# A change to a kernel

A Trainium2 kernel in Tile for eight cores. Each change is traced through the code before it is run; then its result is given, and at the end why.

## The inputs

From the reference program:

~~~python
D_MODEL = 1024
BATCH = 1
SEQ = 1024
DEPTH = 1
SB_HEADS = 8
SB_HEAD_DIM = 64
SB_WIDTH = SB_HEADS * SB_HEAD_DIM
Q_BLOCK = 128
HG_HEADS = 4
HG_KEY_DIM = 128
HG_VAL_DIM = 128
HG_KEY_WIDTH = HG_HEADS * HG_KEY_DIM
HG_WIDTH = HG_HEADS * HG_VAL_DIM
HG_CHUNK = 64
MIX_WIDTH = SB_WIDTH + HG_WIDTH
FFN_HIDDEN = -(-8 * D_MODEL // (3 * 256)) * 256
IN_SIZES = (SB_WIDTH, SB_WIDTH, SB_WIDTH, HG_KEY_WIDTH, HG_KEY_WIDTH,
            HG_WIDTH, HG_WIDTH, D_MODEL, D_MODEL)
IN_WIDTH = sum(IN_SIZES)
EPS = 1e-6
kernel_name = "stickbreaking_hgrn2_gated_hybrid_block"
_drawn_inputs = setup_float32
def setup_float32(seed: int = 0) -> dict:
    key = jax.random.key(0)
    ks = jax.random.split(key, 13)
    n = jax.random.normal
    f32 = jnp.float32
    return {
        "x": n(ks[0], (BATCH, SEQ, D_MODEL), f32),
        "norm1_g": 1.0 + 0.02 * n(ks[1], (DEPTH, D_MODEL), f32),
        "w_in": n(ks[2], (DEPTH, D_MODEL, IN_WIDTH), f32) * D_MODEL ** -0.5,
        "q_norm_g": 1.0 + 0.02 * n(ks[3], (DEPTH, SB_HEAD_DIM), f32),
        "k_norm_g": 1.0 + 0.02 * n(ks[4], (DEPTH, SB_HEAD_DIM), f32),
        "lb_table": 0.5 * n(ks[5], (DEPTH + 1, HG_KEY_WIDTH), f32),
        "hg_norm_g": 1.0 + 0.02 * n(ks[6], (DEPTH, HG_VAL_DIM), f32),
        "w_branch": n(ks[7], (DEPTH, MIX_WIDTH, D_MODEL), f32) * SB_WIDTH ** -0.5,
        "w_out": n(ks[8], (DEPTH, D_MODEL, D_MODEL), f32) * D_MODEL ** -0.5,
        "norm2_g": 1.0 + 0.02 * n(ks[9], (DEPTH, D_MODEL), f32),
        "w_ffn_gate": n(ks[10], (DEPTH, D_MODEL, FFN_HIDDEN), f32) * D_MODEL ** -0.5,
        "w_ffn_up": n(ks[11], (DEPTH, D_MODEL, FFN_HIDDEN), f32) * D_MODEL ** -0.5,
        "w_ffn_down": n(ks[12], (DEPTH, FFN_HIDDEN, D_MODEL), f32) * FFN_HIDDEN ** -0.5,
    }
def setup_float32(seed=0):
    import zlib
    import numpy as np
    out = dict(_drawn_inputs(seed))
    spreads = {}
    factors = {'norm1_g': 3.997,
     'q_norm_g': 23.23,
     'k_norm_g': 32.13,
     'lb_table': 2.899,
     'hg_norm_g': 8.0,
     'norm2_g': 12.999}
    for name, (base, spread) in spreads.items():
        noise = np.random.default_rng([zlib.crc32(name.encode()), seed]).standard_normal(out[name].shape)
        drawn = base * np.exp(spread * noise) if base else spread * noise
        out[name] = __import__('jax').numpy.asarray(drawn.astype(out[name].dtype))
    for name, factor in factors.items():
        out[name] = (out[name] * factor).astype(out[name].dtype)
    return out
def setup_inputs():
    return {k: jnp.asarray(v).astype(jnp.bfloat16) for k, v in setup_float32(0).items()}
~~~

## The kernel

This version passes the check below.

~~~python
import numpy as np
from contextlib import ExitStack
import concourse.bass as bass
import concourse.tile as tile
from concourse import mybir
F32 = mybir.dt.float32
F16 = mybir.dt.float16
BF = mybir.dt.bfloat16
U8 = mybir.dt.uint8
AF = mybir.ActivationFunctionType
OP = mybir.AluOpType
AX = mybir.AxisListType
G8 = [list(range(8))]
EPS = 1e-6
HID = 2816
def input_shard_spec():
    return {}
def _consts():
    i = np.arange(128)
    ident = np.eye(128, dtype=np.float16)
    lstrict = (i[:, None] > i[None, :]).astype(np.float16)
    ones = np.ones((128, 128), np.float16)
    f16 = np.stack([ident, lstrict, ones], axis=1)
    masks = []
    for lv in range(8):
        if lv == 0:
            m = i[:, None] == i[None, :]
        else:
            c = 1 << (lv - 1)
            same = (i[:, None] // (2 * c)) == (i[None, :] // (2 * c))
            m = same & ((i[:, None] // c) % 2 == 0) & ((i[None, :] // c) % 2 == 1)
        masks.append(m)
    u8 = np.stack(masks, axis=1).astype(np.uint8)
    return f16, u8
def kernel(tc, ins, outs):
    nc = tc.nc
    out = outs[0]
    V, S, P, T, D = nc.vector, nc.scalar, nc.gpsimd, nc.tensor, nc.sync
    pid = D.partition_id()
    h = pid // 2
    cf16, cu8 = _consts()
    cf_d = nc.inline_tensor(cf16, name="c_f16")
    cu_d = nc.inline_tensor(cu8, name="c_u8")
    par = np.arange(8) % 2
    par_d = nc.inline_tensor(np.stack([1 - par, par], axis=1).astype(np.float32), name="c_par")
    vh4 = (V.partition_id() % 2) * 4
    spid = S.partition_id()
    sh4 = (spid % 2) * 4
    sbase = (sh4, 4 - sh4)
    dh = (pid % 2) * 512
    dbase = (dh, 512 - dh)
    x_in = ins["x"][0]
    w_in = ins["w_in"][0].rearrange("(k p) n -> p k n", p=128)
    w_br = ins["w_branch"][0].rearrange("(k p) n -> p k n", p=128)
    w_o = ins["w_out"][0].rearrange("(k p) n -> p k n", p=128)
    w_g = ins["w_ffn_gate"][0].rearrange("(k p) n -> p k n", p=128)
    w_u = ins["w_ffn_up"][0].rearrange("(k p) n -> p k n", p=128)
    w_d = ins["w_ffn_down"][0].rearrange("(k p) n -> p k n", p=128)
    NPRE = 3
    with ExitStack() as top:
        pp = top.enter_context(tc.sbuf_pool(name="persist", bufs=1))
        ps = top.enter_context(tc.psum_pool(name="ps", bufs=1))
        def mm(shape=(128, 512), dt=F32):
            return ps.tile(list(shape), dt, name="mm", tag="mm", bufs=3)
        def hgp(shape=(128, 4, 128), dt=F32):
            return ps.tile(list(shape), dt, name="hgp", tag="hgp", bufs=2)
        def tp(shape, dt):
            return ps.tile(list(shape), dt, name="tp", tag="tp", bufs=1)
        def acc(shape):
            return ps.tile(list(shape), F32, name="acc", tag="acc", bufs=2)
        cf = pp.tile([128, 3, 128], F16, name="cf")
        cm = pp.tile([128, 8, 128], U8, name="cm")
        ident, lstrict, ones = cf[:, 0, :], cf[:, 1, :], cf[:, 2, :]
        identb = pp.tile([128, 128], BF, name="identb")
        nhalf = pp.tile([128, 16], F32, name="nhalf")
        V.memset(nhalf[:], -0.5)
        wz = pp.tile([128, 512], BF, name="wz")
        V.memset(wz[:], 0.0)
        wt = pp.tile([128, 16], F32, name="wt")
        S.activation(wt[:], nhalf[:], AF.Tanh)
        wp = acc([128, 512])
        for i in range(14):
            T.matmul(wp[:], lhsT=wz[:, 0:128], rhs=wz[:], start=True, stop=True)
        xown = pp.tile([128, 1024], BF, name="xown")
        wbr = pp.tile([128, 8, 1024], BF, name="wbr")
        wo = pp.tile([128, 8, 1024], BF, name="wo")
        osend = pp.tile([128, 8, 64], BF, name="osend")
        orecv = pp.tile([128, 8, 64], BF, name="orecv")
        xs = pp.tile([128, 8, 3, 128], F16, name="xs")
        xr = pp.tile([128, 8, 3, 128], F16, name="xr")
        Es = pp.tile([128, 128], BF, name="Es")
        Er = pp.tile([128, 8, 128], BF, name="Er")
        Ein = pp.tile([128, 1, 128], BF, name="Ein")
        msk = pp.tile([128, 2], F32, name="msk")
        scr = pp.tile([1, 64], BF, name="scr")
        vecs = pp.tile([128, 24], BF, name="vecs")
        vecf = pp.tile([128, 32], F32, name="vecf")
        ngb = pp.tile([128, 128], BF, name="ngb")
        wgt = [pp.tile([128, 8, 512], BF, name=f"wgt{c}", tag=f"wgt{c}") for c in range(NPRE)]
        wup = [pp.tile([128, 8, 512], BF, name=f"wup{c}", tag=f"wup{c}") for c in range(NPRE)]
        def rms_pow(dst, ssq, n, width):
            V.tensor_scalar(dst, ssq, 1.0 / n, EPS, op0=OP.mult, op1=OP.add)
            return P.tensor_tensor(out=dst, in0=dst, in1=nhalf[:, 0:width], op=OP.pow)
        with tc.sbuf_pool(name="early", bufs=1) as pe, tc.sbuf_pool(name="ph1", bufs=1) as p1, tc.sbuf_pool(name="work", bufs=2) as wk:
            wtok = pe.tile([128, 8, 192], BF, name="wtok")
            wqf = pe.tile([128, 8, 256], BF, name="wqf")
            wig = pe.tile([128, 8, 256], BF, name="wig")
            wgs = pe.tile([128, 8, 256], BF, name="wgs")
            xr_ = [p1.tile([128, 8, 512], BF, name=f"xr{hf}", tag=f"xr{hf}") for hf in range(2)]
            S.dma_start(out=vecs[:, 0:8], in_=ins["norm1_g"][0].rearrange("(k p) -> p k", p=128))
            S.dma_start(out=wqf[:, :, 128:256], in_=w_in[:, :, bass.ds(2048 + (spid // 2) * 128, 128)])
            S.dma_start(out=cf[:], in_=cf_d[:])
            S.dma_start(out=wqf[:, :, 0:128], in_=w_in[:, :, bass.ds(1536 + (spid // 2) * 128, 128)])
            for j, base in enumerate((0, 512, 1024)):
                S.dma_start(out=wtok[:, :, j * 64:(j + 1) * 64], in_=w_in[:, :, bass.ds(base + spid * 64, 64)])
            for sl in range(2):
                for kq in range(2):
                    D.dma_start(out=xr_[sl][:, 4 * kq:4 * kq + 4, :], in_=x_in[bass.ds(dbase[sl], 512), kq * 512:kq * 512 + 512], transpose=True)
            for r in range(2):
                D.dma_start(out=vecs[:, 19 + r:20 + r], in_=ins["lb_table"][r, bass.ds(h * 128, 128)].rearrange("(p o) -> p o", o=1))
            for hf in range(2):
                D.dma_start(out=vecs[64 * hf:64 * hf + 64, 16:17], in_=ins["q_norm_g"][0].rearrange("(p o) -> p o", o=1))
                D.dma_start(out=vecs[64 * hf:64 * hf + 64, 17:18], in_=ins["k_norm_g"][0].rearrange("(p o) -> p o", o=1))
            D.dma_start(out=cm[:], in_=cu_d[:])
            D.dma_start(out=msk[:], in_=par_d[bass.ds(pid, 1), :].to_broadcast([128, 2]))
            for j, base in enumerate((2560, 3072)):
                D.dma_start(out=wig[:, :, j * 128:(j + 1) * 128], in_=w_in[:, :, bass.ds(base + h * 128, 128)])
            for j, base in enumerate((3584, 4608)):
                D.dma_start(out=wgs[:, :, j * 128:(j + 1) * 128], in_=w_in[:, :, bass.ds(base + pid * 128, 128)])
            D.dma_start(out=ngb[:], in_=ins["hg_norm_g"][0:1, :].to_broadcast([128, 128]))
            D.dma_start(out=vecs[:, 8:16], in_=ins["norm2_g"][0].rearrange("(k p) -> p k", p=128))
            D.dma_start(out=xown[:], in_=x_in[bass.ds(pid * 128, 128), :])
            bulk = [(wbr[:, 0:4], w_br[:, 0:4]), (wbr[:, 4:8], w_br[:, 4:8]), (wo[:, 0:4], w_o[:, 0:4]), (wo[:, 4:8], w_o[:, 4:8])]
            for c in range(NPRE):
                bulk += [(wgt[c][:], w_g[:, :, 512 * c:512 * c + 512]), (wup[c][:], w_u[:, :, 512 * c:512 * c + 512])]
            tick = None
            for i, (dst, src) in enumerate(bulk[:-2]):
                if tick is None:
                    D.dma_start(out=dst, in_=src)
                else:
                    with tc.issue_after(tick.ins):
                        D.dma_start(out=dst, in_=src)
                if i >= 1:
                    prev = bulk[i - 1][0]
                    tick = D.dma_start(out=scr[0:1, 2 * i:2 * i + 2], in_=prev[0:1, 0, 0:2])
            g1, g2 = vecf[:, 0:8], vecf[:, 8:16]
            V.tensor_copy(g1, vecs[:, 0:8])
            xT = pe.tile([128, 2, 8, 512], BF, name="xT")
            rstd = p1.tile([128, 8], F32, name="rstd")
            rb = pe.tile([128, 2, 512], F32, name="rb")
            pw_ = []
            def xprep(hf):
                for k in range(8):
                    V.tensor_scalar(xT[:, hf, k, :], xr_[hf][:, k, :], g1[:, k:k + 1], None, op0=OP.mult)
            def stats(hf):
                sq = pe.tile([128, 8, 512], BF, name="sq", tag="sq")
                for q in range(4):
                    xs_ = xr_[hf][:, 2 * q:2 * q + 2, :]
                    if q % 2 == 0:
                        S.activation(sq[:, 2 * q:2 * q + 2, :], xs_, AF.Square)
                    else:
                        V.tensor_tensor(out=sq[:, 2 * q:2 * q + 2, :], in0=xs_, in1=xs_, op=OP.mult)
                pss = tp((128, 512), F32)
                for k in range(8):
                    if hf == 0:
                        T.matmul(wp[:], lhsT=wz[:, 0:128], rhs=wz[:], start=True, stop=True)
                    for b in range(4):
                        T.matmul(pss[:, b:b + 1], lhsT=sq[:, k, b * 128:(b + 1) * 128], rhs=ones[:, 0:1],
                                 start=b == 0 and k == 0, stop=b == 3 and k == 7)
                pw_.append(rms_pow(rstd[:, 4 * hf:4 * hf + 4], pss[:, 0:4], 1024, 4))
                dg = pe.tile([128, 4, 128], F16, name="dg", tag="dg")
                for b in range(4):
                    V.tensor_scalar(dg[:, b, :], ident, rstd[:, 4 * hf + b:4 * hf + b + 1], None, op0=OP.mult)
                prb = tp((128, 512), F32)
                T.matmul(prb[:], lhsT=ones, rhs=dg[:].rearrange("p b f -> p (b f)"), start=True, stop=True)
                S.activation(rb[:, hf, :], prb[:], AF.Copy)
            omlb = vecf[:, 22:24]
            def lbprep():
                V.tensor_copy(vecf[:, 19:21], vecs[:, 19:21])
                lt = vecf[:, 24:25]
                V.tensor_tensor(out=lt, in0=vecf[:, 20:21], in1=vecf[:, 19:20], op=OP.subtract)
                S.activation(lt, lt, AF.Tanh, scale=0.5)
                V.tensor_scalar(vecf[:, 22:23], lt, 0.25, 0.25, op0=OP.mult, op1=OP.add)
                V.tensor_scalar(vecf[:, 23:24], vecf[:, 22:23], -1.0, None, op0=OP.mult)
                V.tensor_scalar(vecf[:, 25:26], vecf[:, 22:23], -1.0, 1.0, op0=OP.mult, op1=OP.add)
            fT = p1.tile([128, 512], F32, name="fT")
            Kd = p1.tile([128, 512], F16, name="Kd")
            Qd = p1.tile([128, 512], F16, name="Qd")
            ig = p1.tile([128, 4, 256], F16, name="ig")
            last_th = []
            def fq():
                hl, nhl, omh = vecf[:, 22:23], vecf[:, 23:24], vecf[:, 25:26]
                pf = mm()
                for k in range(8):
                    T.matmul(pf[:], lhsT=wqf[:, k, 128:256], rhs=xT[:, 0, k, :], start=k == 0, stop=k == 7)
                pq = mm()
                for k in range(8):
                    T.matmul(pq[:], lhsT=wqf[:, k, 0:128], rhs=xT[:, 0, k, :], start=k == 0, stop=k == 7)
                fin = pe.tile([128, 512], F32, name="fin", tag="fin")
                qsg = pe.tile([128, 512], F32, name="qsg", tag="qsg")
                qraw = pe.tile([128, 512], F32, name="qraw", tag="qraw")
                rbo = rb[:, 0, :]
                V.tensor_tensor(out=fin[:], in0=pf[:], in1=rbo, op=OP.mult)
                S.activation(fin[:], fin[:], AF.Tanh, scale=0.5)
                V.tensor_tensor(out=qraw[:], in0=pq[:], in1=rbo, op=OP.mult)
                last_th.append(S.activation(qsg[:], qraw[:], AF.Tanh, scale=0.5))
                S.activation(Kd[:], fin[:], AF.Identity, scale=nhl, bias=hl)
                V.scalar_tensor_tensor(Qd[:], qsg[:], 1.0, qraw[:], op0=OP.add, op1=OP.mult)
                V.tensor_scalar(fT[:], fin[:], hl, omh, op0=OP.mult, op1=OP.add)
            def igproj():
                for jj in range(2):
                    pt = acc((128, 2, 256))
                    for j in range(2):
                        for k in range(8):
                            T.matmul(pt[:, j, :], lhsT=xT[:, 0, k, (2 * jj + j) * 128:(2 * jj + j) * 128 + 128], rhs=wig[:, k, :],
                                     start=k == 0, stop=k == 7)
                    for j in range(2):
                        S.activation(ig[:, 2 * jj + j, :], pt[:, j, :], AF.Copy, scale=rstd[:, 2 * jj + j:2 * jj + j + 1])
            gr = [pe.tile([128, 2, 512], F16, name=f"gr{i}") for i in range(2)]
            def gates(hf):
                for j in range(2):
                    pg = acc((128, 512))
                    for k in range(8):
                        T.matmul(pg[:], lhsT=wgs[:, k, j * 128:(j + 1) * 128], rhs=xT[:, hf, k, :], start=k == 0, stop=k == 7)
                    V.tensor_tensor(out=gr[hf][:, j, :], in0=pg[:], in1=rb[:, hf, :], op=OP.mult)
            At = p1.tile([128, 4, 128], BF, name="At")
            Tt = [fT[:]]
            def levels():
                for lv in range(8):
                    K3, Q3 = Kd[:], Qd[:]
                    if lv == 1:
                        V.tensor_tensor(out=Q3, in0=Q3, in1=Tt[0], op=OP.mult)
                    pa = hgp()
                    for j in range(4):
                        T.matmul(pa[:, j, :], lhsT=K3[:, j * 128:(j + 1) * 128], rhs=Q3[:, j * 128:(j + 1) * 128],
                                 start=True, stop=True)
                    if lv > 0:
                        c = 1 << (lv - 1)
                        m = 512 // (2 * c)
                        Kv = K3.rearrange("p (m two c) -> p m two c", two=2, c=c)
                        Qv = Q3.rearrange("p (m two c) -> p m two c", two=2, c=c)
                        Tv = Tt[0].rearrange("p (m two) -> p m two", two=2)
                        V.tensor_tensor(out=Qv[:, :, 1, :], in0=Qv[:, :, 1, :],
                                        in1=Tv[:, :, 0].unsqueeze(2).to_broadcast([128, m, c]), op=OP.mult)
                        P.tensor_tensor(out=Kv[:, :, 0, :], in0=Kv[:, :, 0, :],
                                        in1=Tv[:, :, 1].unsqueeze(2).to_broadcast([128, m, c]), op=OP.mult)
                        nT = p1.tile([128, m], F32, name=f"T_{lv}")
                        P.tensor_tensor(out=nT[:], in0=Tv[:, :, 0], in1=Tv[:, :, 1], op=OP.mult)
                        Tt[0] = nT[:]
                    mb = cm[:, lv, :].unsqueeze(1).to_broadcast([128, 4, 128])
                    if lv == 0:
                        V.tensor_tensor(out=At[:], in0=pa[:], in1=mb, op=OP.mult)
                    elif lv == 7:
                        S.activation(At[0:64, :, 64:128], pa[0:64, :, 64:128], AF.Copy)
                    else:
                        V.copy_predicated(At[:], mb, pa[:])
            V.tensor_copy(vecf[:, 8:18], vecs[:, 8:18])
            gqk = vecf[:, 21:22]
            V.scalar_tensor_tensor(gqk, vecf[:, 16:17], 0.125, vecf[:, 17:18], op0=OP.mult, op1=OP.mult)
            vq = p1.tile([128, 8, 192], F16, name="vq")
            qn = pe.tile([128, 8, 64], F16, name="qn")
            kn = pe.tile([128, 8, 64], F16, name="kn")
            qT = p1.tile([64, 1024], F16, name="qT")
            kT = p1.tile([64, 1024], F16, name="kT")
            rq = p1.tile([128, 8], F32, name="rq")
            rk = p1.tile([128, 8], F32, name="rk")
            def tokmm(hf):
                for b in range(4 * hf, 4 * hf + 4):
                    pt = hgp((128, 192)) if b == 3 else mm((128, 192))
                    for k in range(8):
                        T.matmul(pt[:], lhsT=xT[:, hf, k, (b % 4) * 128:(b % 4) * 128 + 128], rhs=wtok[:, k, :],
                                 start=k == 0, stop=k == 7)
                    S.activation(vq[:, bass.ds(sbase[hf] + b % 4, 1), :].rearrange("p o f -> p (o f)"), pt[:], AF.Copy, scale=rstd[:, b:b + 1])
            def toknorm(hf):
                bsl = slice(4 * hf, 4 * hf + 4)
                bs = slice(hf * 512, hf * 512 + 512)
                j2 = pe.tile([128, 4, 128], BF, name="j2", bufs=2)
                ss2 = pe.tile([128, 8], F32, name="ss2", bufs=2)
                V.tensor_tensor(out=j2[:], in0=vq[:, bsl, 0:128], in1=vq[:, bsl, 0:128], op=OP.mult)
                V.tensor_reduce(out=ss2[:].rearrange("p (a b) -> p b a", a=2), in_=j2[:].rearrange("p b (a f) -> p b a f", a=2), op=OP.add, axis=AX.X)
                rms_pow(rk[:, bsl], ss2[:, 4:8], 64, 4)
                rms_pow(rq[:, bsl], ss2[:, 0:4], 64, 4)
                V.tensor_tensor(out=kn[:, bsl, :], in0=vq[:, bsl, 64:128], in1=rk[:, bsl].unsqueeze(2).to_broadcast([128, 4, 64]), op=OP.mult)
                t = tp([64, 2, 4, 128], F16)
                for i in range(4):
                    T.transpose(t[:, 1, i, :], kn[:, 4 * hf + i, :], ident)
                V.tensor_copy(kT[:, bs], t[:, 1].rearrange("p a b -> p (a b)"))
                V.tensor_tensor(out=qn[:, bsl, :], in0=vq[:, bsl, 0:64], in1=rq[:, bsl].unsqueeze(2).to_broadcast([128, 4, 64]), op=OP.mult)
                for i in range(4):
                    T.transpose(t[:, 0, i, :], qn[:, 4 * hf + i, :], ident)
                V.tensor_scalar(qT[:, bs], t[:, 0].rearrange("p a b -> p (a b)"), gqk[0:64], None, op0=OP.mult)
            sp, nl = {}, {}
            last_sp = [None]
            spa = [p1.tile([128, 4096], BF, name=f"spa{b}", tag=f"xr{b}") for b in range(2)] + [p1.tile([128, 1024], BF, name="spc")]
            spb = [spa[b // 4][:, b % 4 * 1024:b % 4 * 1024 + 1024] for b in range(9)]
            place = {}
            for (H, i), (b, o, n) in {(0, 0): (0, 0, 512), (0, 1): (1, 0, 384), (0, 3): (1, 768, 128), (0, 2): (2, 0, 256),
                                      (1, 6): (2, 512, 256), (1, 5): (3, 0, 384), (1, 7): (3, 768, 128), (1, 4): (4, 0, 512),
                                      (1, 3): (5, 0, 512), (1, 2): (6, 0, 512), (1, 1): (7, 0, 512), (1, 0): (8, 0, 512)}.items():
                place[H, i] = (spb[b][:, o:o + n], spb[b][:, o + n:o + 2 * n])
            def scores(H):
                for i in range(4 * H + 3, -1, -1):
                    t0 = max(512 * H, 128 * i)
                    n = 512 * H + 512 - t0
                    z = mm()
                    T.matmul(z[:, 0:n], lhsT=kT[:, i * 128:(i + 1) * 128], rhs=qT[:, t0:t0 + n],
                             start=True, stop=True)
                    sp[H, i], nl[H, i] = place[H, i]
                    with tc.issue_after(last_th[-1].ins):
                        S.activation(sp[H, i][:], z[:, 0:n], AF.Softplus)
                    last_sp[0] = S.activation(nl[H, i][:], z[:, 0:n], AF.Softplus, scale=-1.0)
                    if t0 == 128 * i:
                        P.affine_select(out=sp[H, i][:, 0:128], in_=sp[H, i][:, 0:128], pattern=[[1, 128]],
                                        compare_op=OP.is_gt, fill=0.0, base=0, channel_multiplier=-1)
                        P.affine_select(out=nl[H, i][:, 0:128], in_=nl[H, i][:, 0:128], pattern=[[1, 128]],
                                        compare_op=OP.is_gt, fill=30000.0, base=0, channel_multiplier=-1)
            stats(0)
            xprep(0)
            lbprep()
            fq()
            with tc.issue_after(pw_[0].ins):
                P.memset(Er[:, 0, 0:1], 0.0)
                P.memset(xs[:, :, 2, :], 0.0)
            tokmm(0)
            V.tensor_copy(identb[:], ident)
            stats(1)
            xprep(1)
            tokmm(1)
            levels()
            toknorm(0)
            toknorm(1)
            scores(0)
            igproj()
            scores(1)
            kt = tp([128, 4, 128], F16)
            for j in range(4):
                T.transpose(kt[:, j, :], Kd[:, j * 128:(j + 1) * 128], ident)
            ktS = wk.tile([128, 4, 128], F16, name="ktS", bufs=1)
            V.tensor_copy(ktS[:], kt[:])
            pS = hgp()
            for j in range(4):
                T.matmul(pS[:, j, :], lhsT=ktS[:, j, :], rhs=ig[:, j, 0:128], start=True, stop=True)
            ohg = hgp()
            St = [p1.tile([128, 128], F32, name=f"St{j}") for j in range(3)]
            Sb = None
            for j in range(4):
                T.matmul(ohg[:, j, :], lhsT=At[:, j, :], rhs=ig[:, j, 0:128], start=j == 0, stop=False)
                if Sb is not None:
                    T.matmul(ohg[:, j, :], lhsT=Qd[:, j * 128:(j + 1) * 128], rhs=Sb[:], start=False, stop=False)
                if j == 0:
                    V.tensor_copy(St[0][:], pS[:, 0, :])
                else:
                    V.scalar_tensor_tensor(St[j][:] if j < 3 else Es[:], St[j - 1][:], Tt[0][:, j:j + 1], pS[:, j, :], op0=OP.mult, op1=OP.add)
                if j < 3:
                    Sb = wk.tile([128, 128], BF, name="Sb")
                    P.tensor_copy(Sb[:], St[j][:])
            with tc.collective(replica_groups=G8, shared_outs=[Er[:]], sems=1) as cc:
                (rsem,) = cc.sems
                inc = cc.remote_dma_broadcast_einops(Er[:], Es[:], remote_sem=rsem, repeat="R p f -> S p R f")
                cc.wait_inc(rsem, inc, acquire=[Er[:]])
            Tc = p1.tile([128, 4], F32, name="Tc")
            P.tensor_copy(Tc[:, 1:2], Tt[0][:, 0:1])
            for j in (2, 3):
                P.tensor_tensor(out=Tc[:, j:j + 1], in0=Tc[:, j - 1:j], in1=Tt[0][:, j - 1:j], op=OP.mult)
            QE = p1.tile([128, 512], F16, name="QE")
            for j in range(1, 4):
                V.tensor_scalar(QE[:, j * 128:(j + 1) * 128], Qd[:, j * 128:(j + 1) * 128], Tc[:, j:j + 1], None, op0=OP.mult)
            tick = D.dma_start(out=Ein[:], in_=Er[:, bass.ds(h * 2, 1), :])
            for dst, src in bulk[-2:]:
                with tc.issue_after(tick.ins):
                    D.dma_start(out=dst, in_=src)
            Em = p1.tile([128, 128], BF, name="Em")
            emd = V.tensor_scalar(Em[:], Ein[:, 0, :], msk[:, 1:2], None, op0=OP.mult)
            for j in range(4):
                emm = T.matmul(ohg[:, j, :], lhsT=QE[:, j * 128:(j + 1) * 128] if j else Qd[:, 0:128], rhs=Em[:], start=False, stop=j == 3)
            gates(0)
            gates(1)
            xoT = pp.tile([128, 8, 128], BF, name="xoT")
            toT = tp((128, 8, 128), BF)
            for k in range(8):
                T.transpose(toT[:, k, :], xown[:, k * 128:(k + 1) * 128], identb[:])
            S.activation(xoT[:], toT[:], AF.Copy)
            gat = pe.tile([128, 4, 128], F32, name="gat", tag="qsg")
            with tc.issue_after(last_sp[0].ins):
                S.activation(gat[:], ig[:, :, 128:256], AF.Tanh, scale=0.5)
                for hf in range(2):
                    S.activation(xs[:, bass.ds(sbase[hf], 4), 0:2, :].rearrange("p s j f -> p j s f"),
                                 gr[hf][:].rearrange("p j (s f) -> p j s f", s=4), AF.Tanh, scale=0.5)
            V.scalar_tensor_tensor(gat[:], gat[:], 1.0, ig[:, :, 128:256], op0=OP.add, op1=OP.mult)
            V.scalar_tensor_tensor(gat[:], gat[:], 0.25, ngb[:].unsqueeze(1).to_broadcast([128, 4, 128]), op0=OP.mult, op1=OP.mult)
            osq = pe.tile([128, 4, 128], F32, name="osq", tag="fin")
            ssh = p1.tile([128, 4], F32, name="ssh")
            rsh = p1.tile([128, 4], F32, name="rsh")
            for j in range(4):
                hsq = S.activation(osq[:, j, :], ohg[:, j, :], AF.Square, accum_out=ssh[:, j:j + 1])
            rms_pow(rsh[:], ssh[:], 512, 4)
            V.tensor_tensor(out=gat[:], in0=gat[:], in1=ohg[:], op=OP.mult)
            hx = V.tensor_tensor(out=xs[:, bass.ds(vh4, 4), 2, :], in0=gat[:], in1=rsh[:].unsqueeze(2).to_broadcast([128, 4, 128]), op=OP.mult)
            with tc.collective(replica_groups=G8, shared_outs=[xr[:]], sems=1) as cc:
                (rsem,) = cc.sems
                inc = cc.remote_dma_broadcast_einops(xr[:].rearrange("p r j f -> p r (j f)"), xs[:].rearrange("p r j f -> p r (j f)"),
                                                     remote_sem=rsem, rearrange="R p S f -> S p R f")
                cc.wait_inc(rsem, inc, acquire=[xr[:]])
            osb = acc([128, 8, 64])
            first = [True]
            def weights(H):
                A = None
                for i in range(4 * H + 3, -1, -1):
                    t0 = max(512 * H, 128 * i)
                    n = 512 * H + 512 - t0
                    pw = mm()
                    T.matmul(pw[:, 0:n], lhsT=ident, rhs=nl[H, i][:], start=True, stop=False)
                    T.matmul(pw[:, 0:n], lhsT=lstrict, rhs=sp[H, i][:], start=False, stop=A is None)
                    if A is not None:
                        an = A.shape[1]
                        T.matmul(pw[:, n - an:n], lhsT=ones, rhs=A[:], start=False, stop=True)
                    w = wk.tile([128, 512], F16, name="w")
                    with tc.issue_after(last_sp[0].ins):
                        S.activation(w[:, 0:n], pw[:, 0:n], AF.Exp, scale=-1.0)
                    if i > 0:
                        if A is None:
                            A = sp[H, i]
                        else:
                            nA = wk.tile([128, n], BF, name=f"A{n}")
                            an = A.shape[1]
                            V.tensor_tensor(out=nA[:, n - an:n], in0=A[:], in1=sp[H, i][:, n - an:n], op=OP.add)
                            if an < n:
                                V.tensor_copy(nA[:, 0:n - an], sp[H, i][:, 0:n - an])
                            A = nA
                    for j in range(n // 128):
                        tb = t0 // 128 + j
                        T.matmul(osb[:, tb, :], lhsT=w[:, j * 128:(j + 1) * 128], rhs=vq[:, i, 128:192],
                                 start=first[0], stop=(H == 1 and i == 0 and j == n // 128 - 1))
                        first[0] = False
            with tc.issue_after(emm.ins):
                weights(0)
            with tc.issue_after(emm.ins), tc.issue_after(hsq.ins), tc.issue_after(emd.ins):
                weights(1)
            with tc.issue_after(hx.ins):
                V.tensor_copy(osend[:], osb[:])
        with tc.collective(replica_groups=G8, shared_outs=[orecv[:]], sems=1) as cc:
            (rs,) = cc.sems
            inc = cc.remote_dma_broadcast_einops(orecv[:], osend[:], remote_sem=rs, rearrange="R p S f -> S p R f")
            cc.wait_inc(rs, inc, acquire=[orecv[:]])
        with tc.sbuf_pool(name="ph2w", bufs=1, reuse_waits="tile") as p2w, tc.sbuf_pool(name="ph2", bufs=1, reuse_waits="tile") as p2:
            wgt += [p2w.tile([128, 8, min(512, HID - 512 * c)], BF, name=f"wgt{c}") for c in range(NPRE, 6)]
            wup += [p2w.tile([128, 8, min(512, HID - 512 * c)], BF, name=f"wup{c}") for c in range(NPRE, 6)]
            tick = D.dma_start(out=scr[0:1, 60:62], in_=orecv[0:1, 0, 0:2])
            for c in range(NPRE, 6):
                n = wup[c].shape[2]
                with tc.issue_after(tick.ins):
                    D.dma_start(out=wgt[c][:], in_=w_g[:, :, 512 * c:512 * c + n])
                    D.dma_start(out=wup[c][:], in_=w_u[:, :, 512 * c:512 * c + n])
            wdn = [None] * 6
            def ldd(c):
                n = min(4, 22 - 4 * c)
                if c < 2:
                    wdn[c] = p2.tile([128, n, 1024], BF, name=f"wdn{c}")
                else:
                    t = ("wgt%d", "wup%d")[c % 2] % (c // 2 - 1)
                    wdn[c] = pp.tile([128, n, 1024], BF, name=t + "d", tag=t)
                with tc.issue_after(tick.ins):
                    D.dma_start(out=wdn[c][:], in_=w_d[:, 4 * c:4 * c + n, :])
            mixT = [p2.tile([128, 4, 128], F16, name=f"mixT{g}") for g in range(2)]
            m1 = [p2.tile([128, 4, 128], F16, name=f"m1_{g}") for g in range(2)]
            m2 = [p2.tile([128, 4, 128], F16, name=f"m2_{g}") for g in range(2)]
            ohs = p2.tile([128, 4, 128], F16, name="ohs")
            xh = xr[:, :, 2, :].rearrange("p (h r) f -> p h r f", r=2)
            V.tensor_tensor(out=ohs[:], in0=xh[:, :, 0, :], in1=xh[:, :, 1, :], op=OP.add)
            t2 = tp([128, 4, 128], F16)
            for j in range(4):
                T.transpose(t2[:, j, :], ohs[:, j, :], ident)
            ohT = p2.tile([128, 4, 128], F16, name="ohT")
            S.activation(ohT[:], t2[:], AF.Copy)
            for g in range(2):
                pb = hgp()
                for j in range(4):
                    for k in range(4):
                        cs = slice((4 * g + j) * 128, (4 * g + j + 1) * 128)
                        T.matmul(pb[:, j, :], lhsT=wbr[:, 4 + k, cs], rhs=ohT[:, k, :], start=k == 0, stop=k == 3)
                V.scalar_tensor_tensor(m2[g][:], xr[:, 4 * g:4 * g + 4, 1, :], 1.0, pb[:], op0=OP.add, op1=OP.mult)
            t1 = tp([128, 4, 128], BF)
            for j in range(4):
                T.transpose(t1[:, j, :], orecv[:, 2 * j:2 * j + 2, :], identb[:])
            osT = p2.tile([128, 4, 128], BF, name="osT")
            V.tensor_copy(osT[:], t1[:])
            for g in range(2):
                pa = mm((128, 4, 128))
                for j in range(4):
                    for k in range(4):
                        cs = slice((4 * g + j) * 128, (4 * g + j + 1) * 128)
                        T.matmul(pa[:, j, :], lhsT=wbr[:, k, cs], rhs=osT[:, k, :], start=k == 0, stop=k == 3)
                V.scalar_tensor_tensor(m1[g][:], xr[:, 4 * g:4 * g + 4, 0, :], 1.0, pa[:], op0=OP.add, op1=OP.mult)
                V.tensor_tensor(out=mixT[g][:], in0=m1[g][:], in1=m2[g][:], op=OP.add)
            ph = [acc([128, 4, 128]) for q in range(2)]
            hT = [p2.tile([128, 4, 128], F32, name=f"hT{q}") for q in range(2)]
            hgT = [p2.tile([128, 4, 128], BF, name=f"hgT{q}") for q in range(2)]
            phS = [p2.tile([128, 4, 128], F16, name=f"phS{q}") for q in range(2)]
            sqT = [p2.tile([128, 4, 128], F16, name=f"sqT{q}") for q in range(2)]
            for g in range(2):
                for q in range(2):
                    for j in range(4):
                        for k in range(4):
                            cs = slice((4 * q + j) * 128, (4 * q + j + 1) * 128)
                            T.matmul(ph[q][:, j, :], lhsT=wo[:, 4 * g + k, cs], rhs=mixT[g][:, k, :],
                                     start=g == 0 and j == 0 and k == 0, stop=g == 1 and j == 3 and k == 3)
            rh = p2.tile([128, 1], F32, name="rh")
            sh = tp([128, 512], F32)
            for q in range(2):
                V.scalar_tensor_tensor(hT[q][:], ph[q][:], 0.5, xoT[:, 4 * q:4 * q + 4, :], op0=OP.mult, op1=OP.add)
                V.tensor_tensor(out=hgT[q][:], in0=hT[q][:], in1=g2[:, 4 * q:4 * q + 4].unsqueeze(2).to_broadcast([128, 4, 128]), op=OP.mult)
                S.activation(sqT[q][:], hT[q][:], AF.Square, scale=1.0 / 32)
                S.activation(phS[q][:], ph[q][:], AF.Copy, scale=0.5)
            for k in range(8):
                T.matmul(sh[:, 0:1], lhsT=sqT[k // 4][:, k % 4, :], rhs=ones[:, 0:1], start=k == 0, stop=k == 7)
            V.tensor_scalar(rh[:], sh[:, 0:1], EPS, None, op0=OP.add)
            P.tensor_tensor(out=rh[:], in0=rh[:], in1=nhalf[:, 0:1], op=OP.pow)
            dgh = p2.tile([128, 128], F16, name="dgh")
            P.tensor_scalar(dgh[:], ident, rh[:], None, op0=OP.mult)
            T.matmul(sh[:, 128:256], lhsT=ones, rhs=dgh[:], start=True, stop=True)
            rb2 = p2.tile([128, 128], F32, name="rb2")
            V.tensor_copy(rb2[:], sh[:, 128:256])
            hres = p2.tile([128, 1024], F32, name="hres")
            aT = p2.tile([128, 22, 128], BF, name="aT")
            for c in range(6):
                nb = wup[c].shape[2] // 128
                pg = mm((128, 4, 128))
                pu = hgp()
                for j in range(nb):
                    for k in range(8):
                        T.matmul(pg[:, j, :], lhsT=wgt[c][:, k, j * 128:(j + 1) * 128], rhs=hgT[k // 4][:, k % 4, :], start=k == 0, stop=k == 7)
                for j in range(nb):
                    for k in range(8):
                        T.matmul(pu[:, j, :], lhsT=wup[c][:, k, j * 128:(j + 1) * 128], rhs=hgT[k // 4][:, k % 4, :], start=k == 0, stop=k == 7)
                sg = p2.tile([128, 4, 128], F32, name="sg", tag="sg", bufs=2)
                V.tensor_tensor(out=sg[:, 0:nb, :], in0=pg[:, 0:nb, :], in1=rb2[:].unsqueeze(1).to_broadcast([128, nb, 128]), op=OP.mult)
                S.activation(sg[:, 0:nb, :], sg[:, 0:nb, :], AF.Silu)
                V.tensor_tensor(out=aT[:, 4 * c:4 * c + nb, :], in0=sg[:, 0:nb, :], in1=pu[:, 0:nb, :], op=OP.mult)
                if c < 3:
                    ldd(2 * c)
                    ldd(2 * c + 1)
                if c < 2:
                    t3 = mm([128, 4, 128], F16)
                    for k in range(4):
                        T.transpose(t3[:, k, :], phS[c][:, k, :], ident)
                    V.tensor_tensor(out=hres[:, c * 512:c * 512 + 512], in0=t3[:].rearrange("p a b -> p (a b)"),
                                    in1=xown[:, c * 512:c * 512 + 512], op=OP.add)
            n0 = 0
            widths = (256, 256, 256, 256)
            every = [pp.tile([128, 8, w], BF, name=f"every{i}", tag=("wgt2", "wup2")[i]) for i, w in enumerate(widths[:2])]
            every += [p2.tile([128, 8, w], BF, name=f"every{i + 2}") for i, w in enumerate(widths[2:])]
            with tc.collective(replica_groups=G8, shared_outs=[e[:] for e in every], sems=4) as cc:
                for i, w in enumerate(widths):
                    ns = slice(n0, n0 + w)
                    n0 += w
                    po = acc([128, w])
                    for j in range(22):
                        T.matmul(po[:], lhsT=aT[:, j, :], rhs=wdn[j // 4][:, j % 4, ns], start=j == 0, stop=j == 21)
                    osum = p2.tile([128, w], BF, name=f"osum{i}")
                    V.scalar_tensor_tensor(osum[:], po[:], rh[:], hres[:, ns], op0=OP.mult, op1=OP.add)
                    inc = cc.remote_dma_broadcast_einops(every[i][:], osum[:], remote_sem=cc.sems[i], repeat="R p f -> S p R f")
                    cc.wait_inc(cc.sems[i], inc, acquire=[every[i][:]])
                    D.dma_start(out=out[0, :, ns].rearrange("(r p) f -> p r f", r=8), in_=every[i][:])
~~~

## The check

Each version is built for the chip and then run in the instruction-level simulator with its race detector on. The run must end, and the outputs must be finite and agree with the reference within bounds. A version can fail by a data race, a semaphore race, a deadlock, NaN or inf, wrong values, a read of memory that it has not written, or a refusal by the build. The simulator fills memory that was never written with NaN and refuses most reads of bytes that still belong to an earlier tile. Tile gives a tile its slot at its first write; tiles of one tag take their slots in the order in which the code first writes them, while other ready work may be reordered; a deadlock over slots is found when the kernel is built.

## Change 1, to the kernel above

~~~diff
--- before.py
+++ after.py
@@ -116,11 +116,6 @@
             for sl in range(2):
                 for kq in range(2):
                     D.dma_start(out=xr_[sl][:, 4 * kq:4 * kq + 4, :], in_=x_in[bass.ds(dbase[sl], 512), kq * 512:kq * 512 + 512], transpose=True)
-            for r in range(2):
-                D.dma_start(out=vecs[:, 19 + r:20 + r], in_=ins["lb_table"][r, bass.ds(h * 128, 128)].rearrange("(p o) -> p o", o=1))
-            for hf in range(2):
-                D.dma_start(out=vecs[64 * hf:64 * hf + 64, 16:17], in_=ins["q_norm_g"][0].rearrange("(p o) -> p o", o=1))
-                D.dma_start(out=vecs[64 * hf:64 * hf + 64, 17:18], in_=ins["k_norm_g"][0].rearrange("(p o) -> p o", o=1))
             D.dma_start(out=cm[:], in_=cu_d[:])
             D.dma_start(out=msk[:], in_=par_d[bass.ds(pid, 1), :].to_broadcast([128, 2]))
             for j, base in enumerate((2560, 3072)):
@@ -149,32 +144,48 @@
             rstd = p1.tile([128, 8], F32, name="rstd")
             rb = pe.tile([128, 2, 512], F32, name="rb")
             pw_ = []
+            dgl = []
+            csl = []
             def xprep(hf):
                 for k in range(8):
-                    V.tensor_scalar(xT[:, hf, k, :], xr_[hf][:, k, :], g1[:, k:k + 1], None, op0=OP.mult)
+                    with (tc.issue_after(dgl[0].ins) if hf else ExitStack()):
+                        V.tensor_scalar(xT[:, hf, k, :], xr_[hf][:, k, :], g1[:, k:k + 1], None, op0=OP.mult)
             def stats(hf):
                 sq = pe.tile([128, 8, 512], BF, name="sq", tag="sq")
                 for q in range(4):
                     xs_ = xr_[hf][:, 2 * q:2 * q + 2, :]
-                    if q % 2 == 0:
+                    if q % 2 == 0 or (hf == 1 and q == 1):
                         S.activation(sq[:, 2 * q:2 * q + 2, :], xs_, AF.Square)
                     else:
-                        V.tensor_tensor(out=sq[:, 2 * q:2 * q + 2, :], in0=xs_, in1=xs_, op=OP.mult)
+                        with (tc.issue_after(dgl[0].ins) if hf else ExitStack()):
+                            V.tensor_tensor(out=sq[:, 2 * q:2 * q + 2, :], in0=xs_, in1=xs_, op=OP.mult)
+                if hf == 0:
+                    smalls()
                 pss = tp((128, 512), F32)
                 for k in range(8):
                     if hf == 0:
-                        T.matmul(wp[:], lhsT=wz[:, 0:128], rhs=wz[:], start=True, stop=True)
+                        for _ in range(5 if k == 4 else 1):
+                            T.matmul(wp[:], lhsT=wz[:, 0:128], rhs=wz[:], start=True, stop=True)
                     for b in range(4):
-                        T.matmul(pss[:, b:b + 1], lhsT=sq[:, k, b * 128:(b + 1) * 128], rhs=ones[:, 0:1],
-                                 start=b == 0 and k == 0, stop=b == 3 and k == 7)
+                        cs = T.matmul(pss[:, b:b + 1], lhsT=sq[:, k, b * 128:(b + 1) * 128], rhs=ones[:, 0:1],
+                                      start=b == 0 and k == 0, stop=b == 3 and k == 7)
+                csl.append(cs)
                 pw_.append(rms_pow(rstd[:, 4 * hf:4 * hf + 4], pss[:, 0:4], 1024, 4))
                 dg = pe.tile([128, 4, 128], F16, name="dg", tag="dg")
                 for b in range(4):
-                    V.tensor_scalar(dg[:, b, :], ident, rstd[:, 4 * hf + b:4 * hf + b + 1], None, op0=OP.mult)
+                    d = V.tensor_scalar(dg[:, b, :], ident, rstd[:, 4 * hf + b:4 * hf + b + 1], None, op0=OP.mult)
+                dgl.append(d)
                 prb = tp((128, 512), F32)
                 T.matmul(prb[:], lhsT=ones, rhs=dg[:].rearrange("p b f -> p (b f)"), start=True, stop=True)
                 S.activation(rb[:, hf, :], prb[:], AF.Copy)
+            def smalls():
+                for r in range(2):
+                    S.dma_start(out=vecs[:, 19 + r:20 + r], in_=ins["lb_table"][r, bass.ds((spid // 2) * 128, 128)].rearrange("(p o) -> p o", o=1))
+                for hf in range(2):
+                    S.dma_start(out=vecs[64 * hf:64 * hf + 64, 16:17], in_=ins["q_norm_g"][0].rearrange("(p o) -> p o", o=1))
+                    S.dma_start(out=vecs[64 * hf:64 * hf + 64, 17:18], in_=ins["k_norm_g"][0].rearrange("(p o) -> p o", o=1))
             omlb = vecf[:, 22:24]
+            gqk = vecf[:, 21:22]
             def lbprep():
                 V.tensor_copy(vecf[:, 19:21], vecs[:, 19:21])
                 lt = vecf[:, 24:25]
@@ -192,10 +203,12 @@
                 hl, nhl, omh = vecf[:, 22:23], vecf[:, 23:24], vecf[:, 25:26]
                 pf = mm()
                 for k in range(8):
-                    T.matmul(pf[:], lhsT=wqf[:, k, 128:256], rhs=xT[:, 0, k, :], start=k == 0, stop=k == 7)
+                    with (tc.issue_after(csl[0].ins) if k > 3 else ExitStack()):
+                        T.matmul(pf[:], lhsT=wqf[:, k, 128:256], rhs=xT[:, 0, k, :], start=k == 0, stop=k == 7)
                 pq = mm()
                 for k in range(8):
-                    T.matmul(pq[:], lhsT=wqf[:, k, 0:128], rhs=xT[:, 0, k, :], start=k == 0, stop=k == 7)
+                    with tc.issue_after(csl[0].ins):
+                        T.matmul(pq[:], lhsT=wqf[:, k, 0:128], rhs=xT[:, 0, k, :], start=k == 0, stop=k == 7)
                 fin = pe.tile([128, 512], F32, name="fin", tag="fin")
                 qsg = pe.tile([128, 512], F32, name="qsg", tag="qsg")
                 qraw = pe.tile([128, 512], F32, name="qraw", tag="qraw")
@@ -225,8 +238,10 @@
                     V.tensor_tensor(out=gr[hf][:, j, :], in0=pg[:], in1=rb[:, hf, :], op=OP.mult)
             At = p1.tile([128, 4, 128], BF, name="At")
             Tt = [fT[:]]
-            def levels():
+            def levels(hooks):
                 for lv in range(8):
+                    if lv in hooks:
+                        hooks[lv]()
                     K3, Q3 = Kd[:], Qd[:]
                     if lv == 1:
                         V.tensor_tensor(out=Q3, in0=Q3, in1=Tt[0], op=OP.mult)
@@ -252,18 +267,18 @@
                         V.tensor_tensor(out=At[:], in0=pa[:], in1=mb, op=OP.mult)
                     elif lv == 7:
                         S.activation(At[0:64, :, 64:128], pa[0:64, :, 64:128], AF.Copy)
+                    elif lv == 6:
+                        for i in range(2):
+                            S.activation(At[64 * i:64 * i + 32, :, 64 * i + 32:64 * i + 64], pa[64 * i:64 * i + 32, :, 64 * i + 32:64 * i + 64], AF.Copy)
                     else:
                         V.copy_predicated(At[:], mb, pa[:])
-            V.tensor_copy(vecf[:, 8:18], vecs[:, 8:18])
-            gqk = vecf[:, 21:22]
-            V.scalar_tensor_tensor(gqk, vecf[:, 16:17], 0.125, vecf[:, 17:18], op0=OP.mult, op1=OP.mult)
             vq = p1.tile([128, 8, 192], F16, name="vq")
             qn = pe.tile([128, 8, 64], F16, name="qn")
-            kn = pe.tile([128, 8, 64], F16, name="kn")
             qT = p1.tile([64, 1024], F16, name="qT")
             kT = p1.tile([64, 1024], F16, name="kT")
             rq = p1.tile([128, 8], F32, name="rq")
             rk = p1.tile([128, 8], F32, name="rk")
+            nrk = p1.tile([128, 8], F32, name="nrk")
             def tokmm(hf):
                 for b in range(4 * hf, 4 * hf + 4):
                     pt = hgp((128, 192)) if b == 3 else mm((128, 192))
@@ -276,15 +291,15 @@
                 bs = slice(hf * 512, hf * 512 + 512)
                 j2 = pe.tile([128, 4, 128], BF, name="j2", bufs=2)
                 ss2 = pe.tile([128, 8], F32, name="ss2", bufs=2)
-                V.tensor_tensor(out=j2[:], in0=vq[:, bsl, 0:128], in1=vq[:, bsl, 0:128], op=OP.mult)
-                V.tensor_reduce(out=ss2[:].rearrange("p (a b) -> p b a", a=2), in_=j2[:].rearrange("p b (a f) -> p b a f", a=2), op=OP.add, axis=AX.X)
-                rms_pow(rk[:, bsl], ss2[:, 4:8], 64, 4)
-                rms_pow(rq[:, bsl], ss2[:, 0:4], 64, 4)
-                V.tensor_tensor(out=kn[:, bsl, :], in0=vq[:, bsl, 64:128], in1=rk[:, bsl].unsqueeze(2).to_broadcast([128, 4, 64]), op=OP.mult)
                 t = tp([64, 2, 4, 128], F16)
                 for i in range(4):
-                    T.transpose(t[:, 1, i, :], kn[:, 4 * hf + i, :], ident)
-                V.tensor_copy(kT[:, bs], t[:, 1].rearrange("p a b -> p (a b)"))
+                    T.transpose(t[:, 1, i, :], vq[:, 4 * hf + i, 64:128], ident)
+                S.activation(kT[:, bs], t[:, 1].rearrange("p a b -> p (a b)"), AF.Copy)
+                S.activation(j2[:], vq[:, bsl, 0:128], AF.Square)
+                V.tensor_reduce(out=ss2[:].rearrange("p (a b) -> p b a", a=2), in_=j2[:].rearrange("p b (a f) -> p b a f", a=2), op=OP.add, axis=AX.X)
+                rms_pow(rq[:, bsl], ss2[:, 0:4], 64, 4)
+                rms_pow(rk[:, bsl], ss2[:, 4:8], 64, 4)
+                V.tensor_scalar(nrk[:, bsl], rk[:, bsl], -1.0, None, op0=OP.mult)
                 V.tensor_tensor(out=qn[:, bsl, :], in0=vq[:, bsl, 0:64], in1=rq[:, bsl].unsqueeze(2).to_broadcast([128, 4, 64]), op=OP.mult)
                 for i in range(4):
                     T.transpose(t[:, 0, i, :], qn[:, 4 * hf + i, :], ident)
@@ -307,8 +322,8 @@
                              start=True, stop=True)
                     sp[H, i], nl[H, i] = place[H, i]
                     with tc.issue_after(last_th[-1].ins):
-                        S.activation(sp[H, i][:], z[:, 0:n], AF.Softplus)
-                    last_sp[0] = S.activation(nl[H, i][:], z[:, 0:n], AF.Softplus, scale=-1.0)
+                        S.activation(sp[H, i][:], z[:, 0:n], AF.Softplus, scale=rk[:, i:i + 1])
+                    last_sp[0] = S.activation(nl[H, i][:], z[:, 0:n], AF.Softplus, scale=nrk[:, i:i + 1])
                     if t0 == 128 * i:
                         P.affine_select(out=sp[H, i][:, 0:128], in_=sp[H, i][:, 0:128], pattern=[[1, 128]],
                                         compare_op=OP.is_gt, fill=0.0, base=0, channel_multiplier=-1)
@@ -318,19 +333,19 @@
             xprep(0)
             lbprep()
             fq()
-            with tc.issue_after(pw_[0].ins):
-                P.memset(Er[:, 0, 0:1], 0.0)
-                P.memset(xs[:, :, 2, :], 0.0)
             tokmm(0)
             V.tensor_copy(identb[:], ident)
             stats(1)
             xprep(1)
+            with tc.issue_after(pw_[1].ins):
+                P.memset(Er[:, 0, 0:1], 0.0)
+                P.memset(xs[:, :, 2, :], 0.0)
             tokmm(1)
-            levels()
-            toknorm(0)
-            toknorm(1)
+            V.tensor_copy(vecf[:, 8:18], vecs[:, 8:18])
+            V.scalar_tensor_tensor(gqk, vecf[:, 16:17], 0.125, vecf[:, 17:18], op0=OP.mult, op1=OP.mult)
+            levels({3: lambda: toknorm(0), 5: lambda: toknorm(1)})
+            igproj()
             scores(0)
-            igproj()
             scores(1)
             kt = tp([128, 4, 128], F16)
             for j in range(4):
~~~

### Trace

1. The diff in order.
 - The D-queue loads of `lb_table`, `q_norm_g` and `k_norm_g` into `vecs` columns 16, 17, 19, 20 are removed. `smalls()`, on the S queue and called from `stats(0)`, now does them.
 - `xprep(1)` and one V square of `stats(1)` gain an edge to `dgl[0]`. Square q=1 of half 1 moves to S.
 - Four extra `wp` matmuls run at k=4. `csl` collects the last column-sum matmul, and `fq` matmuls get edges to `csl[0]`.
 - `gqk` is named earlier. The `vecs` to `vecf` copy and the `gqk` product move to just before `levels`.
 - `levels` takes hooks, and level 6 becomes two S copies into `At`.
 - `kn` is dropped and `nrk` [128, 8] F32 added. `toknorm` transposes raw keys, and `scores` applies `rk` and `nrk` as the Softplus scale.
 - The P memsets of `Er` and `xs` move after `stats(1)`, with an edge to `pw_[1]`. `igproj` moves before `scores(0)`.

2. Small loads: does every moved column have a writer before its first read? `lbprep` reads `vecs[:, 19:21]`, and `stats(0)`, which calls `smalls()`, comes before it in the code. The later copy reads `vecs[:, 8:18]`: 8..15 come from the D load of `norm2_g`, 16 and 17 from `smalls` over partitions 0..63 and 64..127. Column 18 is outside the slice. The address uses `(spid // 2) * 128`, the S engine's own register, already the form of the `wqf` load; it equals `h * 128`. ACT may issue plain DMAs, and these do not transpose, so the two-transpose-stream hazard is not raised. Tile supplies the waits.

3. `gqk`: its product now follows `tokmm(1)` and precedes `levels`. Its first reader is `toknorm(0)`, in the hook at lv 3. `g2` (columns 8..15) is read only in the last phase. No read is left ahead of its write.

4. Edges: could an `issue_after` close a cycle? `dgl[0]` is appended in `stats(0)` and used when hf=1, in `stats(1)` and `xprep(1)`; both V. `csl[0]` is a T matmul from `stats(0)`, used by `fq`, which follows. `pw_[1]` is a P pow from `stats(1)`, and the memsets are traced after it on P. Every edge points backward in code order on one engine.
 The first four `pf` matmuls have no edge, so they may run ahead of `csl[0]`. Do they hold something it needs? They hold an `mm` slot; `csl[0]` needs `pss` (tag `tp`), `sq` and `ones`. No overlap, so no cycle.

5. Single-slot tags. `sq` has one slot: the S squares of half 1 wait for the last half-0 column-sum matmul, which is `csl[0]`, and that waits only on half-0 squares. `tp` first writes run `pss0, prb0, pss1, prb1, t0, t1, kt, toT, ...`. `t0` is written at lv 3, needing `prb1` released by the S copy to `rb[:, 1, :]`; that copy depends on `stats(1)` only. `t1` at lv 5 needs `qT`'s first half written by V from `t0`, which needs `rq` from P and `gqk`; neither depends on levels 5 to 7. `hgp` sequence is b=3, then `pa` 0..7, `pS`, `ohg`; the hooks take none. `acc` sequence is `wp`, two `igproj` tiles, gates, `osb`, and moving `igproj` before `scores(0)` does not alter it. PSUM stays 3+2+1+2 = 8 banks. All closes.

6. Extra `wp` matmuls: five at k=4, each start and stop. `wp` is in another bank from `pss`, so its bit clear does not touch the `pss` sums. `pss` has `start` only at b=0, k=0; the other columns find clear bits and overwrite, then add. `wp` is never read. The sums stay right.

7. Level 6: are the S copies the mask? For lv 6, c = 32: same 64-group, row in its first 32, column in its second 32. That is rows 0..31 × columns 32..63 and rows 64..95 × columns 96..127. The slices are `64*i:64*i+32` and `64*i+32:64*i+64`, i = 0, 1: identical. The operands start at partitions 0 and 64 on both sides, and S may read PSUM. Level 0 writes all of `At` first, levels 1..5 touch only their masked elements, and level 7 covers rows 0..63, columns 64..127. Nothing is missed or covered twice. The `Kd`/`Qd` updates sit above this branch and still run.

8. `toknorm` index check. `tokmm` stores block b at `sbase[hf] + b % 4`, so `vq` is in natural order on both parities. On an odd core natural blocks 0..3 come from `tokmm(1)`; could the lv 3 hook read too early? `tokmm(1)` stands before `levels`, and the runtime-offset write is to the tile that `toknorm` reads, so Tile orders it. All eight blocks are in code order ahead.

9. Raw transposes. `vq[:, 4*hf+i, 64:128]` is [128, 64] F16, and the output `t[:, 1, i, :]` is [64, 128] F16 in a 2 KiB bank. The Trainium skill's PSUM page says a 2-byte transpose places elements rightly for unit step, even runs and 4-byte starts; runs of 128 satisfy that. S copies `t[:, 1]` to `kT` while T later writes `t[:, 0]` in the same bank and quadrants; that is a collision if unordered. Tile serializes same-bank accesses of two engines within one tile, so it is ordered.

10. Does deferring the key norm preserve the score? Formerly kT = k·rk with rk per key token. Now z = k_raw·qT with keys of block i on z's partitions, and `scale=rk[:, i:i+1]` holds partition p's factor for key 128i+p. The factor leaves the dot product exactly: Softplus(rk·z), and Softplus(-rk·z) through `nrk`. The `gqk` factor (q gain × k gain × 0.125) is still on `qT`. Raw keys are already in F16 `vq`, so `kT` adds no range risk, and z is F32.
 Is the scale legal and written? It is a [128, 1] F32 SBUF operand, which ScalarE takes. For i = 3 (first in `scores(0)`) and i = 0, `toknorm(0)` writes columns 0..3; for i = 7, `toknorm(1)` writes 4..7. `nrk` gets the same halves by V. Complete before `scores`.

11. `ss2`: `j2` is filled for both halves of 128 by S Square; the reduce gives q sums in 0..3 and k sums in 4..7. `rq` and `rk` read those slices. The swap of their order alters nothing. `kn` has no other reader.

12. Memsets: `Er[:, 0, 0:1]` and `xs[:, :, 2, :]` still precede `hx` and both collectives in code order. The zeros for the other core half are therefore in place when `xs` is sent. `spa` reuses tags `xr0`/`xr1`; the new S square reading `xr_[1]` precedes `scores(0)`, so the release covers it.

13. Space: `kn` (1024 bytes a partition) goes and `nrk` (32 bytes) arrives, so SBUF use does not grow.

14. Weighing. No fault was found. The riskiest new access is the Softplus reading `rk[:, i:i+1]` in place of a normalised key; step 10 closes it, since blocks are natural-order and both `toknorm` hooks precede `scores`. What remains is numerical drift from S squares, which is small, or an unseen builder rule. The forecast is that the version passes.

Verdict before the run: it passes the check (chance of passing: 88 in 100).

### Result

The version passed the check.

## Why change 1 passed

A near version read memory that it had not written, or went out of bounds:

~~~text
concourse.bass_interp.WorkerFailure: Worker process crashed during simulation: 1 (exit code 1), 2 (exit code 1), 3 (exit code 1), 4 (exit code 1), 5 (exit code 1), 6 (exit code 1), 7 (exit code 1), 8 (exit code 1)
Worker 1 raised RuntimeError: Attempt to read data for sbuf tensor vecs_142 (id: 24) accessed memory that's partially uninitialized
(The other workers' errors are in this exception's `raised`, and on stderr.)
~~~

From that version to this one:

~~~diff
--- before.py
+++ after.py
@@ -186,4 +186,5 @@
                     S.dma_start(out=vecs[64 * hf:64 * hf + 64, 17:18], in_=ins["k_norm_g"][0].rearrange("(p o) -> p o", o=1))
             omlb = vecf[:, 22:24]
+            gqk = vecf[:, 21:22]
             def lbprep():
                 V.tensor_copy(vecf[:, 19:21], vecs[:, 19:21])
@@ -272,7 +273,4 @@
                     else:
                         V.copy_predicated(At[:], mb, pa[:])
-            V.tensor_copy(vecf[:, 8:18], vecs[:, 8:18])
-            gqk = vecf[:, 21:22]
-            V.scalar_tensor_tensor(gqk, vecf[:, 16:17], 0.125, vecf[:, 17:18], op0=OP.mult, op1=OP.mult)
             vq = p1.tile([128, 8, 192], F16, name="vq")
             qn = pe.tile([128, 8, 64], F16, name="qn")
@@ -344,4 +342,6 @@
                 P.memset(xs[:, :, 2, :], 0.0)
             tokmm(1)
+            V.tensor_copy(vecf[:, 8:18], vecs[:, 8:18])
+            V.scalar_tensor_tensor(gqk, vecf[:, 16:17], 0.125, vecf[:, 17:18], op0=OP.mult, op1=OP.mult)
             levels({3: lambda: toknorm(0), 5: lambda: toknorm(1)})
             igproj()
~~~

The place where this version could most easily have broken is the move of the small loads. `vecs` columns 16 and 17 are now written only by `smalls()`, which runs when `stats(0)` is called. Their reader is `V.tensor_copy(vecf[:, 8:18], vecs[:, 8:18])`. Tile traces dependencies in the order in which the code issues instructions, so a read traced ahead of its only writer gets no wait on it.

In this version the copy stands after `tokmm(1)`, behind `stats(0)`, and before the `toknorm` hooks that use `gqk`. All of columns 8 to 17 therefore have a traced writer first.

The near version kept the copy and the `gqk` product just after the definition of `levels`, before any call of `stats(0)`. At that point columns 8 to 15 had the `norm2_g` load, but 16 and 17 had nothing. The message names `vecs` and "partially uninitialized", which fits that copy. The message does not give the instruction, but the lines that differ are these alone, and the copy is the only one of them that reads `vecs`.

The early `gqk = vecf[:, 21:22]` is only a name for a slice and writes nothing. The deciding rule, a read needs a writer earlier in code order, comes from the message and the code.

On a chip. No chip run of this version is shown, and a pass in the simulator leaves that open.

The trace in hindsight. The forecast was right. Steps 2 and 3 decided it: they name the writers of columns 16 and 17 and place the copy after them, which is where the near version failed. Step 4 holds: each edge joins two instructions of one engine, V for `dgl[0]`, T for `csl[0]` and P for `pw_[1]`, and points backward in code order. Step 5 is too narrow in saying that `csl[0]` "waits only on half-0 squares": it also reads `ones`, which comes from the load of `cf`; nothing in half 1 feeds that load, so its finding stands. Steps 5 and 9 leaned on Tile's slot and same-bank ordering. The pass settles the checker's side of the doubts about `tp` slots, level 6 and the deferred key norm.

To carry over. When loads move into a function that runs later, find every read of those columns traced outside it, and check that the call comes before each such read in code order.
